# A change to a kernel

A Trainium2 kernel in raw Bass. Each change is traced through the code before it is run; then its result is given, and at the end why.

## The inputs

From the reference program:

~~~python
D_MODEL = 1024
BATCH = 1
SEQ = 256
DEPTH = 2
CHUNK = 64
N_A = DEPTH // 2
N_B = DEPTH - N_A
RET_HEADS = 4
RET_DK = D_MODEL // RET_HEADS
RET_DV = 2 * RET_DK
RET_V = RET_HEADS * RET_DV
MLA_HEADS = 8
QK_NOPE = 128
QK_ROPE = 64
V_HEAD = 128
Q_LORA = 256
KV_LORA = 128
Q_BLOCK = 128
N_EXPERTS = 16
N_GROUPS = 4
EXPERTS_PER_GROUP = N_EXPERTS // N_GROUPS
TOP_K = 2
D_EXPERT = 512
ROPE_THETA = 10000.0
EPS = 1e-6
kernel_name = "yoco_retention_mla_grouped_moe"
_drawn_inputs = setup_inputs
def setup_inputs(seed: int = 0) -> dict:
    key = jax.random.key(seed)
    ks = jax.random.split(key, 32)
    f32 = jnp.float32
    D = D_MODEL
    def nrm(k, shape, fan_in, mult=1.0):
        return jax.random.normal(k, shape, f32) * (mult * fan_in ** -0.5)
    def gain(k, shape):
        return 1.0 + 0.02 * jax.random.normal(k, shape, f32)
    offset = jax.random.randint(ks[2], (BATCH, 1), 0, 4096, dtype=jnp.int32)
    positions = offset + jnp.arange(SEQ, dtype=jnp.int32)[None, :]
    return {
        "x": jax.random.normal(ks[0], (BATCH, SEQ, D), f32),
        "c": jax.random.normal(ks[1], (BATCH, D), f32),
        "positions": positions,
        "w_mod": nrm(ks[3], (DEPTH, D, 6 * D), D, 0.5),
        "b_mod": 0.02 * jax.random.normal(ks[4], (DEPTH, 6 * D), f32),
        "norm_mix": gain(ks[5], (DEPTH, D)),
        "norm_ffn": gain(ks[6], (DEPTH, D)),
        "ret_w_in": nrm(ks[7], (N_A, D, 2 * D + 2 * RET_V), D),
        "ret_w_out": nrm(ks[8], (N_A, RET_V, D), RET_V),
        "w_mod_kv": nrm(ks[9], (D, 2 * D), D, 0.5),
        "b_mod_kv": 0.02 * jax.random.normal(ks[10], (2 * D,), f32),
        "norm_kv": gain(ks[11], (D,)),
        "mla_w_kv_a": nrm(ks[12], (D, KV_LORA + QK_ROPE), D),
        "mla_kv_norm": gain(ks[13], (KV_LORA,)),
        "mla_w_kv_b": nrm(ks[14], (KV_LORA, MLA_HEADS * (QK_NOPE + V_HEAD)), KV_LORA),
        "mla_w_q_a": nrm(ks[15], (N_B, D, Q_LORA), D),
        "mla_q_norm": gain(ks[16], (N_B, Q_LORA)),
        "mla_w_q_b": nrm(ks[17], (N_B, Q_LORA, MLA_HEADS * (QK_NOPE + QK_ROPE)), Q_LORA),
        "mla_w_o": nrm(ks[18], (N_B, MLA_HEADS * V_HEAD, D), MLA_HEADS * V_HEAD),
        "router_w": nrm(ks[19], (D, N_EXPERTS), D),
        "router_b": 0.01 * jax.random.normal(ks[20], (N_EXPERTS,), f32),
        "moe_w_gate": nrm(ks[21], (DEPTH, N_EXPERTS, D, D_EXPERT), D),
        "moe_w_up": nrm(ks[22], (DEPTH, N_EXPERTS, D, D_EXPERT), D),
        "moe_w_down": nrm(ks[23], (DEPTH, N_EXPERTS, D_EXPERT, D), D_EXPERT),
        "final_norm": gain(ks[24], (D,)),
    }
def setup_inputs(seed=0):
    import zlib
    import numpy as np
    out = dict(_drawn_inputs(seed))
    spreads = {}
    factors = {'b_mod_kv': 4.69,
     'norm_kv': 8.0,
     'mla_kv_norm': 8.0,
     'mla_q_norm': 8.0,
     'final_norm': 2.86}
    for name, (base, spread) in spreads.items():
        noise = np.random.default_rng([zlib.crc32(name.encode()), seed]).standard_normal(out[name].shape)
        drawn = base * np.exp(spread * noise) if base else spread * noise
        out[name] = __import__('jax').numpy.asarray(drawn.astype(out[name].dtype))
    for name, factor in factors.items():
        out[name] = (out[name] * factor).astype(out[name].dtype)
    return out
~~~

## The kernel

This version passes the check below. Parts that the changes do not touch are left out, as marked.

~~~python
from contextlib import ExitStack
import numpy as np
import concourse.bass as bass
from concourse import mybir
F32 = mybir.dt.float32
I32 = mybir.dt.int32
ALU = mybir.AluOpType
ACT = mybir.ActivationFunctionType
AX = mybir.AxisListType
P = 128
D = 1024
KT = D // P
SEQ = 256
TT = SEQ // P
# ... lines 15 to 17 left out
HALF = ROPE // 2
QL, KVL = 256, 128
NE, NG, EG = 16, 4, 4
DE = 512
PAIRS = NE // 2
SLOTS = 64
ROUNDS = SEQ // SLOTS
# ... lines 25 to 27 left out
C_IDENT = 0
C_TRI = C_IDENT + P
C_ONES = C_TRI + P
C_SLOT = C_ONES + P
C_EARLIER = C_SLOT + SLOTS
C_SUM4 = C_EARLIER + EG * EG
# ... lines 34 to 40 stand in the diff
    i = np.arange(P)
    c[:, C_IDENT:C_IDENT + P] = np.eye(P)
    c[:, C_TRI:C_TRI + P] = i[:, None] < i[None, :]
# ... lines 44 to 49 stand in the diff
    j = np.arange(EG)
    c[:, C_EARLIER:C_EARLIER + EG * EG] = np.where(j[None, :] < j[:, None], -np.finfo(np.float32).tiny, 0).reshape(-1)
    c[:, C_FREQ] = 10000.0 ** (-i / P)
    c[:, C_FREQ + 1] = np.tile(10000.0 ** (-i[:HALF] / HALF), P // HALF)
    n = np.arange(SEQ)
    for h in range(RH):
        g = np.log1p(-(2.0 ** (-5.0 - h)))
        d = n[None, :] - i[:, None]
        c[:, C_DECAY + h * SEQ:C_DECAY + (h + 1) * SEQ] = np.where(d >= 0, np.exp(g * np.maximum(d, 0)), 0) * RDK ** -0.5
    return c
# ... lines 60 to 62 left out
MOD_COL = {0: 0, 1: 48, 2: 96}
# ... lines 64 to 79 left out
STREAM = [("mod", 0), ("mod", 1), ("win", 0), ("win", 1), ("win", 2), ("mod", 2), ("mod", 3)]
# ... lines 81 to 95 left out
N_RET = len(STREAM)
# ... lines 97 to 99 left out
MLA_AT = N_RET + 6 * PAIRS - OUTSIDE
MLA_ITEMS = ["kva", "qa", "kvb", "qb", "wo0", "wo1"]
AT = {item: i for i, item in enumerate(STREAM)}
AT.update({(name, 0): MLA_AT + i for i, name in enumerate(MLA_ITEMS)})
def build_kernel(nc, t, out):
    with ExitStack() as ctx:
        def sb(name, shape, dt=F32):
            return ctx.enter_context(nc.sbuf_tensor(name, shape, dt))
        def sem(name):
            return ctx.enter_context(nc.semaphore(name))
# ... lines 110 to 113 left out
        acc = sb("acc", [P, TT, D])
        gate = sb("gate", [P, 4, D])
        part = sb("part", [P, 2, D])
        cst = sb("cst", [P, C_ALL])
# ... lines 118 to 132 left out
        modc = sb("modc", [P, 112])
        scale = sb("scale", [P, 5, KT])
# ... lines 135 to 140 left out
        score = sb("score", [P, TT, NE])
        biased = sb("biased", [P, TT, NE])
        cmp1 = sb("cmp1", [P, TT * NG * EG * EG])
        cmp2 = sb("cmp2", [P, TT * NG * EG * EG])
        chosen = sb("chosen", [P, TT, NE])
        rank = sb("rank", [P, TT * NE])
# ... lines 147 to 159 stand in the diff
            at[0] += n
            assert at[0] <= ARENA, at[0]
            return arena[:, at[0] - n:at[0]]
        trig = take(1024).rearrange("p (w f s) -> p w f s", w=2, f=2)
# ... lines 164 to 173 left out
        at[0] = spare
# ... lines 175 to 178 left out
        on, sg = acc[:, :, 0:512], acc[:, :, 512:1024]
# ... lines 180 to 186 left out
        at[0] = kept
        xgT = take(1024).rearrange("p (k s) -> p k s", s=P)
        sil = take(DE)
        hid = take(DE)
        hidT = take(DE).rearrange("p (k s) -> p k s", s=P)
# ... lines 192 to 199 stand in the diff
        oT = hnT
        small = take(14)
# ... lines 202 to 215 left out
        bank = [ctx.enter_context(nc.psum_tensor(f"bank{i}", [P, 512], F32)) for i in range(8)]
        mla_bank = bank[4:] + bank[:4]
        att_bank = [mla_bank[7], mla_bank[0], mla_bank[5]]
        ident = cst[:, C_IDENT:C_IDENT + P]
# ... lines 220 to 225 stand in the diff
            return ring[:, i % RING, :]
        kr_w = slot(MLA_AT)[:, 2048:4096].rearrange("p (f k n) -> p f k n", f=2, k=KT)
        qr_w = slot(MLA_AT + 3)[:, 3072:4096].rearrange("p (f k n) -> p f k n", f=2, k=2)
        landed = [[sem(f"landed{f}_{i}") for i in range(RING)] for f in range(2)]
        spare_in = [sem(f"spare_in{i}") for i in range(2)]
        wo_used = sem("wo_used")
        gains_in, gains_turned, gcol_copied = (sem(n) for n in ("gains_in", "gains_turned", "gcol_copied"))
        x_in = [sem(f"x_in{i}") for i in range(TT)]
        small_in, pos_in, cst_in, decay_in, gb_in, fn_in, router_in = (
            sem(n) for n in ("small_in", "pos_in", "cst_in", "decay_in", "gb_in", "fn_in", "router_in"))
# ... lines 236 to 239 left out
        squares, meansq, roots, y_ready = (sem(n) for n in ("squares", "meansq", "roots", "y_ready"))
# ... lines 241 to 250 left out
        mix_done, h_prod, h_ready = sem("mix_done"), sem("h_prod"), sem("h_ready")
# ... lines 252 to 255 left out
        logits, sig_ready, chosen_ready, ranked, bounds_ready = (
# ... lines 257 to 259 left out
        wr_cleared, logit_parts, parts_copied = sem("wr_cleared"), sem("logit_parts"), sem("parts_copied")
        rope_w = sem("rope_w")
        ck_raw, kr_raw, qa_raw, lat_sq, lat_ms, lat_root, lat_norm, lat_turned, ckT_ready, qaT_ready = (
            sem(n) for n in ("ck_raw", "kr_raw", "qa_raw", "lat_sq", "lat_ms", "lat_root", "lat_norm",
                             "lat_turned", "ckT_ready", "qaT_ready"))
        kv_done, kv_act, kv_dve, qb_done, qb_act, qb_dve, kr_mult, kr_ready, qr_mult, qr_ready = (
            sem(n) for n in ("kv_done", "kv_act", "kv_dve", "qb_done", "qb_act", "qb_dve", "kr_mult",
                             "kr_ready", "qr_mult", "qr_ready"))
        att_masked, att_top = sem("att_masked"), sem("att_top")
# ... lines 269 to 278 stand in the diff
            def step(self, eng, ins):
                self.n += 1
                ins.then_inc(self.s, 1)
                eng.wait_ge(self.s, self.n)
        block = ctx.enter_context(nc.Block())
        @block.sync
        def _(sp):
# ... lines 286 to 308 left out
            def load(i, src, halves=(0, 1)):
                if len(src.shape) == 4:
                    dst = slot(i).rearrange("p (a k n) -> p a k n", a=2, k=2)
# ... lines 312 to 315 left out
                dst = slot(i)[:, 0:k * n].rearrange("p (k n) -> p k n", k=k)
# ... lines 317 to 327 left out
            def released(i):
                kind, n = STREAM[i] if i < N_RET else (MLA_ITEMS[i - MLA_AT], 0)
# ... lines 330 to 339 left out
            def first(kind, n, halves=(0, 1)):
# ... lines 341 to 349 left out
            for r in range(EARLY):
                first("win", r, (1,))
            for i in range(AT[("win", EARLY)], N_RET):
# ... lines 353 to 358 stand in the diff
                    released(base - RING + j)
                    load(base + j, matrix(l, 0, j))
                if l == 0:
                    sp.wait_ge(o_done, 2 * RH)
                else:
                    sp.wait_ge(att_o, MH)
                sp.dma_start(down0.rearrange("p (a k) n -> p a k n", a=2), matrix(l, 0, 4)).then_inc(spare_in[0], 16)
                last = matrix(l, 0, 5)
                sp.dma_start(down1[0], last[:, 0]).then_inc(spare_in[1], 16)
# ... lines 368 to 426 left out
                with sp.Fori(4, PAIRS) as pair:
                    begun = sp.value_load(bounds[l][0:1, bass.ds(pair, 1)], min_val=1, max_val=ROUNDS * PAIRS * (l + 1))
                    reload(base + 14, pair, begun)
                if l == 0:
                    total = sp.value_load(bounds[l][0:1, PAIRS:PAIRS + 1], min_val=PAIRS, max_val=ROUNDS * PAIRS * (l + 1))
# ... lines 432 to 437 stand in the diff
            sp.wait_ge(stored, 16 * TT)
        @block.tensor
        def _(pe):
            def arrived(i, extra=None, halves=(0, 1)):
                v = 16 * (i // RING + 1)
                for f in halves:
                    pe.wait_ge(landed[f][i % RING], v if extra is None else extra * 16 + v)
            def keep_warm(n, b):
                for _ in range(n):
                    pe.matmul(bank[b][:], ones, cst[:, 0:512], start=True, stop=True)
# ... lines 448 to 651 left out
            def experts(l):
                n = 1 + 2 * l
                def turn_h(tt, f):
                    for j in range(4):
                        k = 4 * f + j
                        at = bank[(5, 6, 7, 4)[2 * tt + f]][:, j * P:(j + 1) * P]
                        if tt == 1 and f == 1 and j >= 2:
                            at = bank[6][:, (j - 2) * P:(j - 1) * P]
# ... lines 660 to 690 left out
                pe.wait_ge(chosen_ready, l + 1)
                for tt in range(TT):
                    ins = pe.matmul(bank[7][:, 0:NE], ones, chosen[:, tt, :], start=(tt == 0), stop=(tt == 1))
# ... lines 694 to 719 stand in the diff
                                here(0, 1)
                                here(1, 1)
                                pe.wait_ge(S["xg_act"], u + 1)
# ... lines 723 to 725 left out
                            if k == KT // 2 - 1:
                                ins.then_inc(S["gate_half"], 1)
                        ins.then_inc(S["gate_done"], 1)
# ... lines 729 to 753 left out
                        up(0, range(KT)).then_inc(S["up_done"], 1)
                        up(1, range(KT // 2))
                        turn_hidden(0)
# ... lines 757 to 763 stand in the diff
                        down(1, 0)
                        here(4, 1)
                        here(5, 1)
# ... lines 767 to 776 stand in the diff
                    pe.wait_ge(spare_in[i], 16 * (i + 1) * (2 * l + use))
                def here0(j, f):
# ... lines 779 to 782 left out
                def w0(j, k):
# ... lines 784 to 786 left out
                def here2(j, f):
# ... lines 788 to 791 left out
                def w2(j, k):
                    if j >= 2:
                        return in_ring(base + 8 + j, j, k)
                    return gate0[:, k, :] if j == 0 else gate1[k // 4][:, k % 4, :]
                def in_ring(i, j, k):
# ... lines 797 to 811 stand in the diff
            def item(name, k):
                i = AT[(name, 0)]
                arrived(i)
# ... lines 815 to 940 left out
        def _(act):
            A = act.activation
# ... lines 943 to 950 left out
            def late_loads():
# ... lines 952 to 954 left out
                act.dma_start(br[:], t["router_b"].unsqueeze(0).to_broadcast([P, NE])).then_inc(router_in, 16)
                for i, (l, g) in enumerate(((0, 2), (0, 5), (1, 2), (1, 5))):
                    act.dma_start(gate[:, i, :], t["b_mod"][l:l + 1, g * D:(g + 1) * D].to_broadcast([P, D])).then_inc(gb_in, 16)
            def squares_of(n):
                m = n // 2
                if m:
                    l = m - 1
                    total = act.value_load(bounds[l][0:1, PAIRS:PAIRS + 1], min_val=PAIRS, max_val=ROUNDS * PAIRS * (l + 1))
                for tt in range(TT):
# ... lines 964 to 970 stand in the diff
            def modulate(n, dst, which, shift):
                for b in (1, 3):
                    act.wait_ge(y_turned, 2 * n + b + 1)
                    for f in range(2):
                        k = 2 * b + f
                        A(dst[:, k, :], bank[4 + b][:, f * SEQ:(f + 1) * SEQ], ACT.Identity,
                          bias=modc[:, shift + k:shift + k + 1],
                          scale=scale[:, which, k:k + 1]).then_inc(xn_act, 1)
# ... lines 979 to 987 left out
            def modulate_half(f):
# ... lines 989 to 991 left out
                for k in (4 * f + 2, 4 * f + 3):
                    A(xnT[:, k, :], xnT[:, k, :], ACT.Identity, bias=modc[:, k:k + 1],
                      scale=scale[:, 0, k:k + 1]).then_inc(xn_act, 1)
# ... lines 995 to 1029 left out
            def experts(l):
                n = 1 + 2 * l
                def root_of(tt, sq, bias):
                    act.wait_ge(rt_sq, 3 * l + sq)
                    A(root[:, tt:tt + 1], msq[:, sq - 1:sq], ACT.Sqrt, bias=bias, scale=1.0 / D).then_inc(rt_root, 1)
                def copy_turned(b, q):
                    act.wait_ge(h_turned, 4 * l + q + 1)
                    A(xnT[:, 4 * (q % 2):4 * (q % 2) + 4, tok(q // 2)], bank[b][:].rearrange("p (k s) -> p k s", k=4), ACT.Copy).then_inc(ht_act, 1)
                act.wait_ge(h_ready, 4 * l + 2)
                A(y[:, 0, :], h[:, 0, :], ACT.Square, accum_out=msq[:, 0:1]).then_inc(rt_sq, 1)
                root_of(0, 1, eps[:])
                if l == 0:
                    act.wait_ge(fixed_done, 1)
                    A(fixed[:], bank[4][:, 0:NE], ACT.Copy).then_inc(fixed_copied, 1)
                act.wait_ge(h_ready, 4 * l + 3)
                A(y[:, 1, 0:512], h[:, 1, 0:512], ACT.Square, accum_out=msq[:, 1:2]).then_inc(rt_sq, 1)
                copy_turned(5, 0)
                copy_turned(6, 1)
                act.wait_ge(h_ready, 4 * l + 4)
                A(y[:, 1, 512:1024], h[:, 1, 512:1024], ACT.Square, accum_out=msq[:, 2:3]).then_inc(rt_sq, 1)
                act.wait_ge(rstd_ready, 3 * l + 2)
                root_of(1, 3, msq[:, 3:4])
                act.wait_ge(h_turned, 4 * l + 4)
                A(xnT[:, 6:8, tok(1)], bank[6][:, 0:2 * P].rearrange("p (k s) -> p k s", k=2), ACT.Copy).then_inc(ht_act, 1)
# ... lines 1054 to 1076 stand in the diff
            modulate(2, hnT, 4, MOD_COL[2])
            modulate(2, xnT, 2, MOD_COL[1])
            act.wait_ge(fixed_done, 2)
            A(fixed[:], mla_bank[7][:, 0:NE], ACT.Copy).then_inc(fixed_copied, 1)
            for tt in range(TT):
                act.wait_ge(ck_raw, 1)
                A(cn[:, tt, :], mla_bank[4][:, tt * KVL:(tt + 1) * KVL], ACT.Square, accum_out=msq[:, tt:tt + 1]).then_inc(lat_sq, 1)
# ... lines 1084 to 1127 left out
        def _(dve):
# ... lines 1129 to 1308 left out
            for w, b in VECS:
                c = MOD_COL[w] + KT * b
                n = ROWV.index((w, b))
                src = bank[6][:, 0:64].rearrange("p (k r) -> p r k", k=KT)[:, n:n + 2]
                bias = (gcol[:, :, 0:2] if w == 2 else cols[:, :, 1 + 6 * w + b:3 + 6 * w + b]).rearrange("p k v -> p v k")
# ... lines 1314 to 1319 left out
            for w in range(2):
                n = ROWV.index((w, 3))
                src = bank[6][:, 64:128].rearrange("p (k r) -> p r k", k=KT)[:, n:n + 2]
                own.step(dve, dve.tensor_tensor(ffn_n[:, w], src, cols_n[:, :, 4 + 6 * w:6 + 6 * w].rearrange("p k v -> p v k"), ALU.add))
            def router_prep(l):
# ... lines 1325 to 1329 left out
                dve.tensor_reduce(shifted[:], moved.rearrange("p k e -> p e k"), AX.X, ALU.add).then_inc(prep_ready, 1)
            router_prep(0)
            gate_store(len(MODV) - 1, 1)
            def mixed(l, banks):
                def weighted(i):
                    tt, n = i // 2, i % 2
                    s = slice(n * 512, (n + 1) * 512)
                    dve.wait_ge(mix_done, 4 * l + i + 1)
# ... lines 1338 to 1348 stand in the diff
                dve.tensor_scalar(msq[:, 3:4], msq[:, 1:2], 1.0 / D, EPS, ALU.mult, ALU.add).then_inc(rstd_ready, 1)
                weighted(3)
# ... lines 1351 to 1358 stand in the diff
                dve.tensor_copy(xnT[:, 0:4, tok(1)], bank[7][:].rearrange("p (k s) -> p k s", k=4)).then_inc(ht_dve, 1)
                dve.wait_ge(h_turned, 4 * l + 4)
                dve.tensor_copy(xnT[:, 4:6, tok(1)], bank[4][:, 0:2 * P].rearrange("p (k s) -> p k s", k=2)).then_inc(ht_dve, 1)
# ... lines 1362 to 1391 left out
                own.step(dve, dve.tensor_scalar(grank[:], grank[:], 1.0, None, ALU.is_lt))
                dve.scalar_tensor_tensor(chosen[:].rearrange("p t (g e) -> p (t g) e", g=NG),
# ... lines 1394 to 1403 stand in the diff
                own.step(dve, dve.tensor_tensor(over, most[0:1, 0, :].unsqueeze(2).to_broadcast([1, PAIRS, ROUNDS - 1]),
                                                cst[0:1, C_OVER:C_OVER + ROUNDS - 1].unsqueeze(1).to_broadcast([1, PAIRS, ROUNDS - 1]), ALU.is_gt))
                own.step(dve, dve.tensor_reduce(most[0:1, 1, :], over, AX.X, ALU.add))
                own.step(dve, dve.tensor_tensor_scan(boundf[:, 1:PAIRS + 1], cst[0:1, C_ONES:C_ONES + PAIRS], most[0:1, 1, :], boundf[:, 0:1],
# ... lines 1408 to 1443 stand in the diff
                        s = slice(f * 256, (f + 1) * 256)
                        dve.wait_ge(S["up_done"], u * 2 + f + 1)
                        dve.tensor_tensor(hid[:, s].rearrange("p (k j) -> p j k", k=2), bank[1 + f][:, 0:256].rearrange("p (j k) -> p j k", k=2),
# ... lines 1447 to 1467 stand in the diff
            experts(0)
            normed(2)
# ... lines 1470 to 1538 left out
        def _(pool):
            pool.memset(cpad[:].rearrange("p k n -> p (k n)"), 0.0).then_inc(cpad_cleared, 1)
            pool.memset(wr[:].rearrange("p k n -> p (k n)"), 0.0).then_inc(wr_cleared, 1)
            for n in range(8):
                pool.wait_ge(rope_mult, n + 1)
                r, b = n // 2, n % 2
                dst = (qT, kT)[r % 2]
                k = 4 * (r // 2) + 2 * b
                pool.tensor_tensor(dst[:, k, :], prod[:, 0, 0:SEQ], prod[:, 1, SEQ:2 * SEQ], ALU.subtract)
                pool.tensor_tensor(dst[:, k + 1, :], prod[:, 1, 0:SEQ], prod[:, 0, SEQ:2 * SEQ], ALU.add).then_inc(rope_done, 1)
            def into_h(s):
                for i in range(3):
                    tt, n = i // 2, i % 2
                    c = slice(n * 512, (n + 1) * 512)
                    pool.wait_ge(h_prod, 4 * s + i + 1)
                    pool.tensor_tensor(h[:, tt, c], h[:, tt, c], acc[:, tt, c], ALU.add).then_inc(h_ready, 1)
            def router_rows(l):
                for tt in range(TT):
# ... lines 1557 to 1564 stand in the diff
            for f in range(2):
                src = kva[:, :, KVL + f * HALF:KVL + (f + 1) * HALF]
                pool.tensor_copy(kr_w[:, f].rearrange("p k (c n) -> p k c n", c=4),
                                 src.unsqueeze(2).to_broadcast([P, KT, 4, HALF])).then_inc(rope_w, 1)
# ... lines 1569 to 1578 left out
            for g in range(4):
                q = slice(32 * g, 32 * g + 32)
                pool.tensor_tensor(krT[q, g, 0, :], mprod[q, 0, 0:SEQ], mprod[q, 1, SEQ:2 * SEQ], ALU.subtract)
                pool.tensor_tensor(krT[q, g, 1, :], mprod[q, 1, 0:SEQ], mprod[q, 0, SEQ:2 * SEQ], ALU.add).then_inc(kr_ready, 1)
            pool.wait_ge(qr_mult, 4)
            pool.tensor_tensor(qrT[:, 0, :, :].rearrange("p g s -> p (g s)"), mprod[:, 0, :], mprod[:, 3, :], ALU.subtract).then_inc(qr_ready, 1)
# ... lines 1585 to 1590 stand in the diff
def kernel(**inputs):
# ... lines 1592 to 1598 stand in the diff
    out = nc.dram_tensor("out", (1, SEQ, D), F32, kind="ExternalOutput").ap()
    build_kernel(nc, args, out)
    r = run(nc, [{f"in_{name}": a for name, a in arrays.items()}], core_ids=[0])
    return r.results[0]["out"]
~~~

## The check

Each version is built for the chip and then run in the instruction-level simulator with its race detector on. The run must end, and the outputs must be finite and agree with the reference within bounds. A version can fail by a data race, a semaphore race, a deadlock, NaN or inf, wrong values, a read of memory that it has not written, or a refusal by the build. The simulator fills memory that was never written with NaN and refuses most reads of bytes that still belong to an earlier tile.

## Change 1, to the kernel above

~~~diff
--- before.py
+++ after.py
@@ -34,7 +34,9 @@
 C_ROW = C_SUM4 + NE
 C_FREQ = C_ROW + 2 * P - 1
 C_OVER = C_FREQ + 2
-C_DECAY = C_OVER + ROUNDS - 1
+C_TOKEN = C_OVER + ROUNDS - 1
+C_DECAY = C_TOKEN + TT
+NO_ROW = 1024
 C_ALL = C_DECAY + RH * SEQ
 def constants():
     c = np.zeros((P, C_ALL), np.float32)
@@ -44,6 +46,7 @@
     c[:, C_ONES:C_ONES + P] = 1
     c[:, C_SLOT:C_SLOT + SLOTS] = np.arange(SLOTS) + 1
     c[:, C_OVER:C_OVER + ROUNDS - 1] = SLOTS * np.arange(1, ROUNDS) + 0.5
+    c[:, C_TOKEN:C_TOKEN + TT] = 2 * (i[:, None] + P * np.arange(TT)) - NO_ROW
     for e in range(NE):
         c[e::32, C_SUM4 + e] = 1
     c[:, C_ROW + P - 1] = 1
@@ -147,13 +150,18 @@
         gsum = sb("gsum", [P, TT * NG])
         grank = sb("grank", [P, TT * NG])
         den = sb("den", [P, TT])
-        combine = sb("combine", [P, TT, NE])
+        table = sb("table", [P, TT, 2, NE])
+        combine = table[:, :, 1, :]
+        info = sb("info", [P, 2])
+        row_id = sb("row_id", [P, 1], I32)
+        place_two = sb("place_two", [P, TT, 2])
         place = sb("place", [P, TT, NE])
         most = sb("most", [P, 2, PAIRS])
         bounds = [sb(f"bounds{l}", [P, 16], I32) for l in range(2)]
         boundf = sb("boundf", [1, 16])
         zeros = sb("zeros", [1, 16])
         slot_id = sb("slot_id", [P, SLOTS])
+        slot_last = sb("slot_last", [P, SLOTS])
         arena = sb("arena", [P, ARENA])
         at = [0]
         def take(n):
@@ -192,8 +200,8 @@
         yg = take(D)
         parts = sil[:, 0:SEQ]
         pick = take(256).rearrange("p (t s) -> p t s", t=TT)
-        pickw = take(256).rearrange("p (t s) -> p t s", t=TT)
-        pickwT = take(256).rearrange("p (t s) -> p t s", t=TT)
+        pick_last = take(256).rearrange("p (t s) -> p t s", t=TT)
+        pickT = take(256).rearrange("p (t s) -> p t s", t=TT)
         assert at[0] <= spare
         at[0] = kept
         hnT = take(2048).rearrange("p (k s) -> p k s", s=SEQ)
@@ -220,6 +228,7 @@
         tri = cst[:, C_TRI:C_TRI + P]
         ones = cst[:, C_ONES:C_ONES + P]
         slots0 = cst[:, C_SLOT:C_SLOT + SLOTS]
+        outs = [nc.dram_tensor(f"outs{l}", (2 * SEQ, D), F32, kind="Internal").ap() for l in range(2)]
         def tok(tt):
             return slice(tt * P, (tt + 1) * P)
         def slot(i):
@@ -269,10 +278,12 @@
         att_score, att_max, att_exp, att_prob, prob_turned, probT_ready, att_o, oT_ready = (
             sem(n) for n in ("att_score", "att_max", "att_exp", "att_prob", "prob_turned",
                              "probT_ready", "att_o", "oT_ready"))
-        MOE = ["slots_ready", "picked", "weights_turned", "gathered", "xg_dve", "xg_act", "pickwT_ready", "gate_half", "gate_done", "up_done",
+        MOE = ["slots_ready", "picked", "info_done", "info_ready", "row_ready", "scattered", "gathered", "xg_dve", "xg_act", "gate_half", "gate_done", "up_done",
                "sil_ready", "hid_ready", "hid_turned", "hidT_act", "hidT_dve", "down_done", "yg_ready",
                "comb_done", "h_added"]
         S = {n: sem(n) for n in MOE}
+        placed, table_ready, picked_last, cleared, back_in, back_added, held, row_none = (
+            sem(n) for n in ("placed", "table_ready", "picked_last", "cleared", "back_in", "back_added", "held", "row_none"))
         class Count:
             def __init__(self, s):
                 self.s, self.n = s, 0
@@ -353,6 +364,7 @@
                 kind, n = STREAM[i]
                 released(i - RING)
                 load(i, source(kind, n))
+            sp.dma_start(outs[0], t["zeros"].to_broadcast([2 * SEQ, D])).then_inc(cleared, 16)
             for l in range(2):
                 base = MOE_AT[l]
                 for j in range(4):
@@ -432,6 +444,7 @@
                     for j, kind in enumerate(MLA_ITEMS):
                         freed(j, total)
                         load(MLA_AT + j, source(kind, 0))
+                    sp.dma_start(outs[1], t["zeros"].to_broadcast([2 * SEQ, D])).then_inc(cleared, 16)
             for tt in range(TT):
                 sp.wait_ge(h_ready, 8 + tt + 1)
                 sp.dma_start(out[0, tok(tt), :], acc[:, tt, :]).then_inc(stored, 16)
@@ -694,26 +707,38 @@
                 ins.then_inc(counted, 1)
                 pe.matmul(bank[4][:, 0:TT * NE], tri, chosen[:].rearrange("p t e -> p (t e)"), start=True, stop=False)
                 pe.matmul(bank[4][:, NE:2 * NE], ones, chosen[:, 0, :], start=False, stop=True).then_inc(ranked, 1)
-                keep_warm(3, 5)
+                keep_warm(1, 5)
                 pe.wait_ge(y_ready, 2 * n + 2)
                 pe.wait_ge(bounds_ready, l + 1)
-                def rounds(begin, end, here, w):
+                pe.wait_ge(table_ready, l + 1)
+                if l == 0:
+                    pe.sem_inc(S["info_done"], 1)
+                def rounds(pair, begin, end, here, w, last=False):
+                    chosen_slots = pick_last if last else pick
                     with pe.Fori(begin, end) as u:
-                        pe.wait_ge(S["picked"], u * 2 + 1)
+                        if last:
+                            pe.wait_ge(S["picked"], u)
+                        else:
+                            pe.wait_ge(S["picked"], u + 1)
                         for k in range(KT):
                             for tt in range(TT):
                                 ins = pe.matmul(bank[4 + k // 4][:, (k % 4) * P:(k % 4 + 1) * P],
-                                                y[:, tt, k * P:(k + 1) * P], pick[:, tt, :],
+                                                y[:, tt, k * P:(k + 1) * P], chosen_slots[:, tt, :],
                                                 start=(tt == 0), stop=(tt == TT - 1))
+                                if k == 0 and tt == 0 and not last:
+                                    ins.then_inc(S["comb_done"], 4)
                             if k % 4 == 3:
                                 ins.then_inc(S["gathered"], 1)
-                        pe.wait_ge(S["picked"], u * 2 + 2)
+                        pe.wait_ge(S["yg_ready"], u * 2 + 2)
+                        if last:
+                            for tt in range(TT):
+                                pe.transpose(bank[6][:, tok(tt)], pick_last[:, tt, :], ident)
                         for tt in range(TT):
-                            ins = pe.transpose(bank[6][:, tok(tt)], pickw[:, tt, :], ident)
-                        ins.then_inc(S["weights_turned"], 1)
+                            ins = pe.matmul(bank[6][:, SEQ:SEQ + 4], chosen_slots[:, tt, :], table[:, tt, :, bass.ds(pair * 2, 2)],
+                                            start=(tt == 0), stop=(tt == TT - 1))
+                        ins.then_inc(S["info_done"], 1)
                         here(0, 0)
                         here(1, 0)
-                        pe.wait_ge(S["h_added"], u * 4 + 4 * l + 4)
                         pe.wait_ge(S["xg_dve"], u + 1)
                         for k in range(KT):
                             if k == KT // 2:
@@ -757,7 +782,7 @@
                         up(1, range(KT // 2, KT)).then_inc(S["up_done"], 1)
                         here(4, 0)
                         here(5, 0)
-                        pe.wait_ge(S["pickwT_ready"], u + 1)
+                        pe.wait_ge(S["info_ready"], u + 1)
                         pe.wait_ge(S["hidT_act"], u + 1)
                         down(0, 0)
                         turn_hidden(1)
@@ -767,10 +792,12 @@
                         pe.wait_ge(S["hidT_dve"], u + 1)
                         for n2 in range(2):
                             down(n2, 1).then_inc(S["down_done"], 1)
+                        if not last:
+                            return
                         for n2 in range(2):
-                            pe.wait_ge(S["yg_ready"], u * 2 + n2 + 1)
+                            pe.wait_ge(S["yg_ready"], u * 2 + n2 + 3)
                             for tt in range(TT):
-                                pe.matmul(bank[(2, 3, 0, 1)[2 * n2 + tt]][:], pickwT[:, tt, :],
+                                pe.matmul(bank[(2, 3, 0, 1)[2 * n2 + tt]][:], pickT[:, tt, :],
                                           yg[:, n2 * 512:(n2 + 1) * 512], start=True, stop=True).then_inc(S["comb_done"], 1)
                 base = MOE_AT[l]
                 def outside(i, use):
@@ -797,15 +824,18 @@
                     return slot(i).rearrange("p (k n) -> p k n", k=(KT if j < 4 else 4))[:, k, :]
                 def bound(at, least):
                     return pe.value_load(bounds[l][0:1, at], min_val=least, max_val=ROUNDS * PAIRS * (l + 1))
-                rounds(bound(slice(0, 1), 0) if l else 0, bound(slice(1, 2), 1), here0, w0)
-                rounds(bound(slice(1, 2), 1), bound(slice(2, 3), 1),
+                rounds(0, bound(slice(0, 1), 0) if l else 0, bound(slice(1, 2), 1), here0, w0)
+                rounds(1, bound(slice(1, 2), 1), bound(slice(2, 3), 1),
                        lambda j, f: arrived(base + 4 + j, halves=(f,)), lambda j, k: in_ring(base + 4 + j, j, k))
-                rounds(bound(slice(2, 3), 1), bound(slice(3, 4), 1), here2, w2)
-                with pe.Fori(3, PAIRS) as pair:
+                rounds(2, bound(slice(2, 3), 1), bound(slice(3, 4), 1), here2, w2)
+                with pe.Fori(3, PAIRS - 1) as pair:
                     begin = bound(bass.ds(pair, 1), 1)
                     end = bound(bass.ds(pair + 1, 1), 1)
-                    rounds(begin, end, lambda j, f: arrived(base - 4 + j, pair, (f,)),
+                    rounds(pair, begin, end, lambda j, f: arrived(base - 4 + j, pair, (f,)),
                            lambda j, k: in_ring(base - 4 + j, j, k))
+                pe.wait_ge(picked_last, l + 1)
+                rounds(PAIRS - 1, bound(slice(PAIRS - 1, PAIRS), PAIRS - 1), bound(slice(PAIRS, PAIRS + 1), PAIRS),
+                       lambda j, f: arrived(base - 4 + j, PAIRS - 1, (f,)), lambda j, k: in_ring(base - 4 + j, j, k), last=True)
             experts(0)
             keep_warm(3, 7)
             turn_y(2)
@@ -964,7 +994,7 @@
                     if n == 0:
                         act.wait_ge(x_in[tt], 16)
                     else:
-                        act.wait_ge(S["h_added"], total * 4 + 4 * l + 3 + tt)
+                        act.wait_ge(S["h_added"], total * 4 + tt)
                     A(y[:, tt, :], h[:, tt, :], ACT.Square, accum_out=msq[:, tt:tt + 1]).then_inc(squares, 1)
                     act.wait_ge(meansq, 2 * m + tt + 1)
                     A(root[:, tt:tt + 1], var[:, tt:tt + 1], ACT.Sqrt).then_inc(roots, 1)
@@ -1054,23 +1084,33 @@
                 act.wait_ge(logit_ready, l + 1)
                 A(score[:].rearrange("p t e -> p (t e)"), logit[:].rearrange("p t e -> p (t e)"), ACT.Sigmoid).then_inc(sig_ready, 1)
                 act.wait_ge(bounds_ready, l + 1)
-                with act.Fori(0, PAIRS) as pair:
-                    begin = act.value_load(bounds[l][0:1, bass.ds(pair, 1)], min_val=0, max_val=ROUNDS * PAIRS * (l + 1))
-                    end = act.value_load(bounds[l][0:1, bass.ds(pair + 1, 1)], min_val=1, max_val=ROUNDS * PAIRS * (l + 1))
-                    with act.Fori(begin, end) as u:
-                        act.wait_ge(S["gathered"], u * 2 + 2)
-                        for j in range(4):
-                            k = 4 + j
-                            ins = A(xgT[:, k, :], bank[5][:, tok(j)], ACT.Identity,
-                                    bias=modc[:, MOD_COL[l] + 24 + k:MOD_COL[l] + 25 + k],
-                                    scale=scale[:, 1 + 2 * l, k:k + 1])
-                        ins.then_inc(S["xg_act"], 1)
-                        act.wait_ge(S["weights_turned"], u + 1)
-                        A(pickwT.rearrange("p t s -> p (t s)"), bank[6][:, 0:SEQ], ACT.Copy).then_inc(S["pickwT_ready"], 1)
-                        act.wait_ge(S["gate_done"], u + 1)
-                        A(sil, bank[0][:], ACT.Silu).then_inc(S["sil_ready"], 1)
-                        act.wait_ge(S["hid_turned"], u * 2 + 1)
-                        A(hidT[:, 0:2, :], bank[3][:, 0:SEQ].rearrange("p (k s) -> p k s", k=2), ACT.Copy).then_inc(S["hidT_act"], 1)
+                def round_of(u, last):
+                    act.wait_ge(S["gathered"], u * 2 + 2)
+                    for j in range(4):
+                        k = 4 + j
+                        ins = A(xgT[:, k, :], bank[5][:, tok(j)], ACT.Identity,
+                                bias=modc[:, MOD_COL[l] + 24 + k:MOD_COL[l] + 25 + k],
+                                scale=scale[:, 1 + 2 * l, k:k + 1])
+                    ins.then_inc(S["xg_act"], 1)
+                    act.wait_ge(S["info_done"], u + 2)
+                    act.wait_ge(S["yg_ready"], u * 2 + 2)
+                    act.wait_ge(S["row_ready"], u + l + 2)
+                    if last:
+                        A(pickT.rearrange("p t s -> p (t s)"), bank[6][:, 0:SEQ], ACT.Copy)
+                    for e in range(2):
+                        r = slice(e * 64, (e + 1) * 64)
+                        ins = A(info[r, :], bank[6][r, SEQ + e:SEQ + 4:2], ACT.Copy)
+                    ins.then_inc(S["info_ready"], 1)
+                    act.wait_ge(S["gate_done"], u + 1)
+                    A(sil, bank[0][:], ACT.Silu).then_inc(S["sil_ready"], 1)
+                    act.wait_ge(S["hid_turned"], u * 2 + 1)
+                    A(hidT[:, 0:2, :], bank[3][:, 0:SEQ].rearrange("p (k s) -> p k s", k=2), ACT.Copy).then_inc(S["hidT_act"], 1)
+                def bound(i, least):
+                    return act.value_load(bounds[l][0:1, i:i + 1], min_val=least, max_val=ROUNDS * PAIRS * (l + 1))
+                with act.Fori(bound(0, 0) if l else 0, bound(PAIRS - 1, PAIRS - 1)) as u:
+                    round_of(u, False)
+                with act.Fori(bound(PAIRS - 1, PAIRS - 1), bound(PAIRS, PAIRS)) as u:
+                    round_of(u, True)
             experts(0)
             act.dma_start(gate[:, 0, :], t["final_norm"].unsqueeze(0).to_broadcast([P, D])).then_inc(fn_in, 16)
             squares_of(2)
@@ -1338,11 +1378,6 @@
                     dve.tensor_tensor(acc[:, tt, s], bank[banks[i]][:], gate[:, 2 * l, s], ALU.mult).then_inc(h_prod, 1)
                 for i in range(3):
                     weighted(i)
-                for b in (0, 1, 2, 3):
-                    if b in banks[:3]:
-                        dve.wait_ge(h_prod, 4 * l + banks.index(b) + 1)
-                    if b != banks[3]:
-                        dve.memset(bank[b][:], 0.0).then_inc(S["comb_done"], 1)
                 dve.wait_ge(rt_root, 2 * l + 1)
                 dve.reciprocal(rstd[:, 0:1], root[:, 0:1]).then_inc(rstd_ready, 1)
                 dve.wait_ge(rt_sq, 3 * l + 2)
@@ -1351,8 +1386,6 @@
                 dve.wait_ge(h_prod, 4 * l + 4)
                 s = slice(512, 1024)
                 dve.tensor_tensor(h[:, 1, s], h[:, 1, s], acc[:, 1, s], ALU.add).then_inc(h_ready, 1)
-                if banks[3] < 4:
-                    dve.memset(bank[banks[3]][:], 0.0).then_inc(S["comb_done"], 1)
             def experts(l):
                 n = 1 + 2 * l
                 dve.wait_ge(h_turned, 4 * l + 3)
@@ -1394,10 +1427,10 @@
                                          rank[:].rearrange("p (g e) -> p g e", e=EG), 2.0,
                                          grank[:].unsqueeze(2).to_broadcast([P, G, EG]), ALU.is_lt, ALU.mult).then_inc(chosen_ready, 1)
                 dve.wait_ge(chosen_ready, l + 1)
-                own.step(dve, dve.tensor_tensor(combine[:], score[:], chosen[:], ALU.mult))
-                own.step(dve, dve.tensor_reduce(den[:], combine[:], AX.X, ALU.add))
+                own.step(dve, dve.tensor_tensor(combine, score[:], chosen[:], ALU.mult))
+                own.step(dve, dve.tensor_reduce(den[:], combine, AX.X, ALU.add))
                 own.step(dve, dve.reciprocal(den[:], den[:]))
-                own.step(dve, dve.tensor_tensor(combine[:], combine[:], den[:].unsqueeze(2).to_broadcast([P, TT, NE]), ALU.mult))
+                own.step(dve, dve.tensor_tensor(combine, combine, den[:].unsqueeze(2).to_broadcast([P, TT, NE]), ALU.mult))
                 dve.wait_ge(counted, l + 1)
                 own.step(dve, dve.tensor_reduce(most[0:1, 0, :], bank[7][0:1, 0:NE].rearrange("p (g e) -> p g e", e=2), AX.X, ALU.max))
                 over = cmp1[0:1, 0:PAIRS * (ROUNDS - 1)].rearrange("p (g r) -> p g r", g=PAIRS)
@@ -1408,36 +1441,29 @@
                                                      ALU.add, ALU.add))
                 dve.tensor_copy(bounds[l][0:1, :], boundf[:]).then_inc(bounds_ready, 1)
                 dve.wait_ge(ranked, l + 1)
-                own.step(dve, dve.scalar_tensor_tensor(place[:].rearrange("p t e -> p (t e)"), bank[4][:, 0:2 * NE], 1.0,
-                                                       chosen[:].rearrange("p t e -> p (t e)"), ALU.add, ALU.mult))
-                dve.tensor_copy(slot_id[:], slots0).then_inc(S["slots_ready"], 1)
+                dve.scalar_tensor_tensor(place[:].rearrange("p t e -> p (t e)"), bank[4][:, 0:2 * NE], 1.0,
+                                         chosen[:].rearrange("p t e -> p (t e)"), ALU.add, ALU.mult).then_inc(placed, 1)
+                for tt in range(TT):
+                    ins = dve.scalar_tensor_tensor(table[:, tt, 0, :], rank[:, tt * NE:(tt + 1) * NE], cst[:, C_TOKEN + tt:C_TOKEN + tt + 1],
+                                                   chosen[:, tt, :], ALU.add, ALU.mult)
+                ins.then_inc(table_ready, 1)
                 dve.wait_ge(bounds_ready, l + 1)
+                if l == 0:
+                    dve.sem_inc(S["yg_ready"], 2)
+                    dve.sem_inc(S["h_added"], 1)
                 def into_h(u):
                     for i in range(4):
                         n2, tt = i // 2, i % 2
                         a = h[:, tt, n2 * 512:(n2 + 1) * 512]
-                        dve.wait_ge(S["comb_done"], u * 4 + 4 * l + i + 1)
+                        dve.wait_ge(S["comb_done"], u * 4 + i + 1)
                         dve.tensor_tensor(a, bank[(2, 3, 0, 1)[i]][:], a, ALU.add).then_inc(S["h_added"], 1)
-                if l == 0:
-                    dve.wait_ge(S["comb_done"], 4)
-                def round_of(u, pair):
-                    dve.wait_ge(S["slots_ready"], PAIRS * l + pair + u + 1)
-                    four = [P, TT, 2, SLOTS]
-                    v, vw = (x.rearrange("p t (e s) -> p t e s", e=2) for x in (pick, pickw))
-                    dve.tensor_tensor(v, slot_id[:].unsqueeze(1).unsqueeze(1).to_broadcast(four),
-                                      place[:, :, bass.ds(pair * 2, 2)].unsqueeze(3).to_broadcast(four),
-                                      ALU.is_equal).then_inc(S["picked"], 1)
-                    dve.wait_ge(S["picked"], u * 2 + 1)
-                    dve.tensor_tensor(vw, v, combine[:, :, bass.ds(pair * 2, 2)].unsqueeze(3).to_broadcast(four),
-                                      ALU.mult).then_inc(S["picked"], 1)
-                    dve.tensor_scalar(slot_id[:], slot_id[:], float(SLOTS), None, ALU.add).then_inc(S["slots_ready"], 1)
-                    if isinstance(pair, int):
-                        dve.wait_ge(y_ready, 2 * n + 2)
-                    into_h(u)
+                def round_of(u, last):
                     dve.wait_ge(S["gathered"], u * 2 + 1)
                     for k in range(4):
                         ins = dve.tensor_scalar(xgT[:, k, :], bank[4][:, tok(k)], scale[:, 1 + 2 * l, k:k + 1],
                                                 modc[:, MOD_COL[l] + 24 + k:MOD_COL[l] + 25 + k], ALU.mult, ALU.add)
+                        if k == 0 and not last:
+                            ins.then_inc(S["h_added"], 4)
                     ins.then_inc(S["xg_dve"], 1)
                     dve.wait_ge(S["sil_ready"], u + 1)
                     for f in range(2):
@@ -1447,21 +1473,22 @@
                                           sil[:, s].rearrange("p (j k) -> p j k", k=2), ALU.mult).then_inc(S["hid_ready"], 1)
                     dve.wait_ge(S["hid_turned"], u * 2 + 2)
                     dve.tensor_copy(hidT[:, 2:4, :], bank[4][:, 0:SEQ].rearrange("p (k s) -> p k s", k=2)).then_inc(S["hidT_dve"], 1)
+                    dve.wait_ge(S["info_ready"], u + 1)
+                    dve.wait_ge(S["scattered"], u * 16 + 16 * (l + 1))
                     for n2 in range(2):
                         s = slice(n2 * 512, (n2 + 1) * 512)
                         dve.wait_ge(S["down_done"], u * 2 + n2 + 1)
-                        dve.tensor_tensor(yg[:, s], bank[6 + n2][:], gate[:, 2 * l + 1, s], ALU.mult).then_inc(S["yg_ready"], 1)
-                begin = dve.value_load(bounds[l][0:1, 0:1], min_val=0, max_val=ROUNDS * PAIRS * (l + 1)) if l else 0
-                with dve.Fori(begin, dve.value_load(bounds[l][0:1, 1:2], min_val=1, max_val=ROUNDS * PAIRS * (l + 1))) as u:
-                    round_of(u, 0)
-                with dve.Fori(1, PAIRS) as pair:
-                    begin = dve.value_load(bounds[l][0:1, bass.ds(pair, 1)], min_val=1, max_val=ROUNDS * PAIRS * (l + 1))
-                    end = dve.value_load(bounds[l][0:1, bass.ds(pair + 1, 1)], min_val=1, max_val=ROUNDS * PAIRS * (l + 1))
-                    dve.tensor_copy(slot_id[:], slots0).then_inc(S["slots_ready"], 1)
-                    with dve.Fori(begin, end) as u:
-                        round_of(u, pair)
-                total = dve.value_load(bounds[l][0:1, PAIRS:PAIRS + 1], min_val=PAIRS, max_val=ROUNDS * PAIRS * (l + 1))
-                into_h(total)
+                        dve.scalar_tensor_tensor(yg[:, s], bank[6 + n2][:], info[:, 1:2], gate[:, 2 * l + 1, s],
+                                                 ALU.mult, ALU.mult).then_inc(S["yg_ready"], 1)
+                    if last:
+                        dve.wait_ge(back_added, 8 * (l + 1))
+                        into_h(u)
+                def bound(i, least):
+                    return dve.value_load(bounds[l][0:1, i:i + 1], min_val=least, max_val=ROUNDS * PAIRS * (l + 1))
+                with dve.Fori(bound(0, 0) if l else 0, bound(PAIRS - 1, PAIRS - 1)) as u:
+                    round_of(u, False)
+                with dve.Fori(bound(PAIRS - 1, PAIRS - 1), bound(PAIRS, PAIRS)) as u:
+                    round_of(u, True)
                 if l == 0:
                     own.step(dve, dve.tensor_copy(boundf[:, 0:1], boundf[:, PAIRS:PAIRS + 1]))
             mixed(0, (0, 1, 2, 3))
@@ -1557,8 +1584,75 @@
                     pool.wait_ge(rstd_ready, 3 * l + 1 + 2 * tt)
                     pool.tensor_scalar(y[:, tt, :].rearrange("p (k j) -> p j k", k=KT), h[:, tt, :].rearrange("p (j k) -> p j k", k=KT),
                                        rstd[:, tt:tt + 1], None, ALU.mult).then_inc(y_ready, 1)
+            def experts(l):
+                def hold(s, value):
+                    pool.wait_ge(s, value)
+                    pool.sem_inc(held, 1)
+                def pick_of(dst, slots, places):
+                    for tt in range(TT):
+                        for e in range(2):
+                            ins = pool.tensor_scalar(dst[:, tt, e * SLOTS:(e + 1) * SLOTS], slots,
+                                                     places[:, tt, e:e + 1], None, ALU.is_equal)
+                    return ins
+                def scatter(src):
+                    pool.indirect_dma_start(out=outs[l], out_offset=bass.IndirectOffsetOnAxis(ap=row_id[:, 0:1], axis=0), in_=src,
+                                            in_offset=None, bounds_check=2 * SEQ - 1, oob_is_err=False).then_inc(S["scattered"], 16)
+                def bound(at, least):
+                    return pool.value_load(bounds[l][0:1, at], min_val=least, max_val=ROUNDS * PAIRS * (l + 1))
+                pool.tensor_scalar(row_id[:], ones[:, 0:1], float(NO_ROW), None, ALU.mult).then_inc(S["row_ready"], 1)
+                if l == 0:
+                    pool.memset(yg, 0.0).then_inc(S["row_ready"], 1)
+                pool.wait_ge(cleared, 16 * (l + 1))
+                pool.wait_ge(bounds_ready, l + 1)
+                pool.wait_ge(placed, l + 1)
+                pick_of(pick_last, slots0, place[:, :, NE - 2:NE]).then_inc(picked_last, 1)
+                pool.tensor_scalar(slot_last[:], slots0, float(SLOTS), None, ALU.add).then_inc(S["slots_ready"], 1)
+                with pool.Fori(0, PAIRS - 1) as pair:
+                    begin = bound(bass.ds(pair, 1), 0)
+                    end = bound(bass.ds(pair + 1, 1), 1)
+                    hold(S["slots_ready"], PAIRS * l + pair + begin + 1)
+                    hold(S["info_done"], begin + 1)
+                    pool.tensor_copy(slot_id[:], slots0)
+                    pool.tensor_copy(place_two[:], place[:, :, bass.ds(pair * 2, 2)]).then_inc(S["slots_ready"], 1)
+                    with pool.Fori(begin, end) as u:
+                        hold(S["slots_ready"], PAIRS * l + pair + u + 2)
+                        hold(S["info_done"], u + 1)
+                        pick_of(pick, slot_id[:], place_two).then_inc(S["picked"], 1)
+                        hold(S["picked"], u + 1)
+                        pool.tensor_scalar(slot_id[:], slot_id[:], float(SLOTS), None, ALU.add).then_inc(S["slots_ready"], 1)
+                        hold(S["row_ready"], u + l + 2)
+                        hold(S["yg_ready"], u * 2 + 2)
+                        scatter(yg)
+                        hold(S["scattered"], u * 16 + 16 * (l + 1))
+                        hold(S["info_ready"], u + 1)
+                        pool.tensor_scalar(row_id[:], info[:, 0:1], float(NO_ROW), None, ALU.add).then_inc(S["row_ready"], 1)
+                first = bound(slice(PAIRS - 1, PAIRS), PAIRS - 1)
+                hold(S["row_ready"], first + l + 2)
+                hold(S["yg_ready"], first * 2 + 2)
+                scatter(yg)
+                hold(S["scattered"], first * 16 + 16 * (l + 1))
+                pool.tensor_scalar(row_id[:], ones[:, 0:1], float(NO_ROW), None, ALU.mult).then_inc(row_none, 1)
+                pool.wait_ge(row_none, l + 1)
+                for f, dst in enumerate((acc, part)):
+                    pool.dma_start(dst[:], outs[l].rearrange("(t p f) n -> f p t n", p=P, f=2)[f]).then_inc(back_in, 16)
+                pool.wait_ge(back_in, 32 * (l + 1))
+                for n in range(2):
+                    for tt in range(TT):
+                        c = slice(n * 512, (n + 1) * 512)
+                        for f, src in enumerate((acc, part)):
+                            pool.tensor_tensor(h[:, tt, c], h[:, tt, c], src[:, tt, c], ALU.add).then_inc(back_added, 1)
+                            pool.wait_ge(back_added, 8 * l + 4 * n + 2 * tt + f + 1)
+                with pool.Fori(bound(slice(PAIRS - 1, PAIRS), PAIRS - 1), bound(slice(PAIRS, PAIRS + 1), PAIRS)) as u:
+                    hold(S["info_done"], u + 2)
+                    pick_of(pick_last, slot_last[:], place[:, :, NE - 2:NE]).then_inc(S["picked"], 1)
+                    hold(S["picked"], u + 1)
+                    pool.tensor_scalar(slot_last[:], slot_last[:], float(SLOTS), None, ALU.add).then_inc(S["slots_ready"], 1)
+                    hold(S["slots_ready"], PAIRS * l + PAIRS + u + 1)
+                    pool.sem_inc(S["row_ready"], 1)
+                    scatter(part[:, 0, :])
             into_h(0)
             router_rows(0)
+            experts(0)
             kva = slot(MLA_AT)[:, 0:KT * 192].rearrange("p (k n) -> p k n", k=KT)
             for f in range(2):
                 pool.wait_ge(landed[f][MLA_AT % RING], 16 * (MLA_AT // RING + 1))
@@ -1585,6 +1679,7 @@
             pool.tensor_tensor(qrT[:, 1, :, :].rearrange("p g s -> p (g s)"), mprod[:, 1, :], mprod[:, 2, :], ALU.add).then_inc(qr_ready, 1)
             into_h(1)
             router_rows(1)
+            experts(1)
 _INS = ["x", "c", "positions", "w_mod", "b_mod", "norm_mix", "norm_ffn", "ret_w_in", "ret_w_out", "w_mod_kv",
         "b_mod_kv", "norm_kv", "mla_w_kv_a", "mla_kv_norm", "mla_w_kv_b", "mla_w_q_a", "mla_q_norm", "mla_w_q_b",
         "mla_w_o", "router_w", "router_b", "moe_w_gate", "moe_w_up", "moe_w_down", "final_norm"]
@@ -1592,7 +1687,7 @@
     import concourse.bacc as bacc
     from concourse.bass_utils import run_bass_kernel_spmd as run
     nc = bacc.Bacc("TRN2", target_bir_lowering=False, num_devices=1, dynamic_dma_scratch_size=1024)
-    arrays = {"constants": constants()}
+    arrays = {"constants": constants(), "zeros": np.zeros((1, D), np.float32)}
     arrays.update({name: np.ascontiguousarray(inputs[name]) for name in _INS})
     args = {name: nc.dram_tensor(f"in_{name}", a.shape, mybir.dt.from_np(a.dtype), kind="ExternalInput").ap()
             for name, a in arrays.items()}
~~~

### Trace

1. The diff, hunk by hunk.
- Constants: `C_TOKEN` columns hold `2*token - 1024`; `NO_ROW = 1024`.
- SBUF: `table` (with `combine` as its second half), `info`, `row_id` (int32), `place_two`, `slot_last`; `pick_last` and `pickT` replace `pickw` and `pickwT`.
- DRAM `outs[l]` of shape [512, 1024]; new semaphores.
- SP: two broadcast DMAs of `zeros` into `outs`, on `cleared`.
- PE: `rounds` gains `pair` and `last`, an info matmul into `bank[6][:, 256:260]`, and loses the `h_added` wait; the combine runs only when `last`.
- ACT: `h_added` wait value, `info` copies, loop split.
- DVE: bank memsets removed, `table` written, picks removed, `yg` scaled by `info[:, 1:2]`, `into_h` only when `last`.
- Pool: new `experts` with picks, scatter, read-back and adds into `h`.
- Host: input `zeros`.

2. Counts on `h_added`. The seed is 1. A round that is not last adds 4 from the `k == 0` instruction; a last round adds 4 in `into_h`. With 8 rounds the total is 33. ACT waits `total*4 + tt` = 32 and 33. The order in `into_h` is (n2, tt) = (0,0), (0,1), (1,0), (1,1), giving 30, 31, 32, 33. Tile 0 is complete at 32 and tile 1 at 33, so the waits match.

3. Counts on `comb_done`. The memset increments are gone. Rounds 0 to 6 add 4 each, 28 in all. `into_h(7)` waits 29 to 32, met by the four combine matmuls. In layer 1 `u` continues from 8 and the same form holds.

4. Counts on `picked`, `info_done`, `slots_ready`. After the pick of non-last round u, `picked` is u+1, which PE waits for. In the last loop the pool increments in trip u for the following trip, and PE waits for u: at u=7 the value 7 stands already, and `picked_last` covers the first `pick_last`. `info_done` is seeded 1 and reaches u+2 after round u; the pool holds u+1 before it rewrites `pick`, which covers the gather and info matmuls of round u-1, since the Trainium skill's "TensorE: Matmul & The Clock Gate" states that matmuls complete in program order. `slots_ready`, layer 0: `slot_last` gives 1; pair 0 holds 1, copy gives 2; u=0 holds 2, add gives 3; pair 1 with begin 1 holds 3. After pair 6: 1+7+7 = 15; the last trip adds 1 and holds 8+7+1 = 16. Layer 1 starts at 17 and holds 8+0+8+1 = 17. All are met exactly.

5. Counts on `row_ready`, `scattered`, `yg_ready`. Layer 0 starts with 2 on `row_ready`; trip u holds u+2 and ends at u+3. The last trip's `sem_inc` gives 10 at u=7; layer 1 adds 1, and u=8 holds 8+1+2 = 11. `scattered`: trip u holds 16(u+1). The scatter after the loop gives 128, which DVE at u=7 needs. The last-loop scatter gives 144; layer 1 at u=8 needs 128+32 = 160, after its own first scatter. Is there a cycle? PE round u needs `yg_ready` 2u+2 from DVE round u-1, which needs `scattered` 16u from pool trip u-1, which needs `yg_ready` 2u. No cycle forms, so no deadlock follows from the printed waits.

6. Values. `table[:, tt, 0, :]` is `(rank + 2*token - 1024) * chosen`; adding 1024 gives row `2*token + rank`, with rank 0 or 1 for a chosen expert by `is_lt 2.0`. An empty slot sums to 0 and gives row 1024, above `bounds_check` 511, and is skipped. The four info columns are (row e0, row e1, weight e0, weight e1); the slice `SEQ+e:SEQ+4:2` picks row and weight of expert e for partitions 64e to 64e+63. The read-back `(t p f)` gives row 256t + 2p + f, which equals `2*token + f`. The arithmetic is consistent.

7. Bank 6. The info matmul waits `yg_ready` 2u+2, after DVE read banks 6 and 7. ACT reads after `info_done` u+2. `down(0, 0)` follows `info_ready` u+1. The transposes at columns 0:256 do not accumulate, and the info group opens with `start`. Closed by those three waits.

8. The removed PE wait on `h_added`. The gate and up matmuls and `turn_hidden(0)` of a second last round, or of layer 1, write banks 0 to 3 after `xg_dve` u+1, which DVE raises from an instruction queued after `into_h`. That increment orders the bank reads only if DVE completion runs in order; this is plausible for one in-order queue and is left as a minor risk.

9. `pick_last` against its earlier users. It is taken from the arena after `at[0] = kept`, the same start as `hnT` (2048 columns): 1024+512+512+512+1024 = 3584 precede `pick`, so the picks lie beyond `hnT`; what else aliases them is left out. The pool writes it after `placed`, late in the routing. `yg` is different: `pool.memset(yg, 0.0)` runs directly after `router_rows(0)`, with no wait of its own. `router_rows` waited on `rstd_ready`, which follows `h_ready` and so the end of the mixer. The aliases of `yg` are in lines left out; `parts` lies in `sil`, not `yg`.

10. Neighbours on the pool, `slot_id`. In trip u: `tensor_scalar(slot_id, slot_id, ...)`, then at the next pair `hold(slots_ready)` precedes the copy. `place_two` is rewritten after `hold(picked)` of the earlier trip. The copy into `slot_id` carries no increment itself; the next instruction's increment does. Each core serves its own partitions in order, so this holds on the chip.

11. Neighbours on ACT, `info`. ACT writes after `yg_ready` 2u+2 and `row_ready` u+l+2, covering both readers of round u-1. At u=0 both values come from seeds and the memset. The pool reads after `info_ready`. Closed.

12. `row_id` in the last loop. It is set to 1024 after `hold(scattered)` and guarded by `row_none`. The last-loop `scatter(part[:, 0, :])` is followed by no pool wait on `scattered`. With one last round it raises `scattered` from 128 to 144, and nobody waits for 144. This DMA reads `row_id` and `part[:, 0, :]`. The next write of `row_id` is the first line of `experts(1)`, with no wait on `scattered` before it. The next pool wait is `hold(scattered, 160)` at u=8, after another scatter has been issued on the same semaphore. So the write of `row_id` in layer 1 is ordered after the DMA only by issue order. The Trainium skill's "DMA: Bandwidth & Descriptors" states that the completion semaphore is the ordering a kernel has. Any reuse of `part` between the layers has the same gap; those lines are left out.

13. The same gap touches `outs[0]`, which is not used again, and in layer 1 no `hold` on `scattered` follows the final scatter. With several last rounds, DVE at u+1 waits for the scatter of trip u, so only the final one stays loose.

14. Legality. The indirect DMA is issued from the pool, as required. The pool touches no PSUM. The pool's `is_equal` with a pointer scalar, the int32 output from fp32, the register-indexed matmul operand and `return` inside `pe.Fori` depend on the builder; the Trainium skill does not say. Two `then_inc` calls never fall on one instruction.

15. Weighing. Counts and values agree, so deadlock and wrong values are unlikely. The access with no closing line is the trailing scatter's read of `row_id` and `part` against later writes, present on every schedule although harmless in time. A refusal at build is possible but not shown. The forecast is a data race, with a pass as the next likeliest outcome if the offset read is treated as done at issue.

Verdict before the run: it fails with a data race (chance of passing: 36 in 100).

### Result

The version failed with a data race.

~~~text
RaceCondition: Serialization hazard (Pool instruction with Q7 core 2 reading SBUF partitions 32-47 then Pool instruction with Q7 core 0 reading SBUF partitions 32-47): the earlier instruction completes at semaphore $225 >= 144 and engine Pool has only waited for $225 >= 128 when the current instruction issues; two Q7 cores both reading, or both writing, the same 16 SBUF partitions at the same time can corrupt data and hang the Pool engine (seen on trn2 hardware). Make the Pool engine wait for the earlier instruction's completion before it issues the current one.
Earlier instruction:
I-4988 :  PL DMACopy out=[dt.float32@outs0_set:[[1024, 512], [1, 1024]]] in=[dt.float32@part_set:[[2048, 128], [1, 1024]], dt.int32@row_id_set:[[1, 128], [1, 1]], R[Pool_val_511_4986]] queue=qPoolDynamic mode=Copy oob_is_err=False cce_op=AluOpType.bypass single_packet=False ant_dge_precooked=False  update:S[scattered]+=16
Current instruction:
I-5005 :  PL TensorTensor out=[dt.float32@xnT_set+66048:[[2048, 32], [1, 256]]] in=[dt.float32@acc_set+65536:[[2048, 32], [1, 256]], dt.float32@acc_set+66304:[[2048, 32], [1, 256]]] op=AluOpType.subtract 
~~~

## Trying a fix

Step 12 found it: the Pool passes `hold(S["scattered"], first * 16 + 16 * (l + 1))` at 128, then the last-loop `scatter(part[:, 0, :])` (I-4988) ends at 144 unawaited, so I-5005, on `q` from partition 32, lets core 0 meet core 2. The Pool must wait in each trip, which also separates successive last scatters.

~~~diff
--- before.py
+++ after.py
@@ -1651,4 +1651,5 @@
                     pool.sem_inc(S["row_ready"], 1)
                     scatter(part[:, 0, :])
+                    hold(S["scattered"], u * 16 + 16 * (l + 2))
             into_h(0)
             router_rows(0)
~~~

At u=7 in layer 0 the new wait is 112+32=144, exactly the trailing scatter's full count; in layer 1 a last trip gives 16u+48, again every scatter issued. The scatter depends on nothing later, so no deadlock follows. The wait also precedes the rewrite of `row_id` and the rope adds. What remains is a fault hidden behind this one: another engine's later write of `part`, in left-out lines, or a count in layer 1. A pass is more likely than not. Chance of passing: 69 in 100.

The patched version passed the check.

The run confirms 144 in layer 0 and a reachable count in layer 1; it was not run on a chip. The patch cures the fault, giving up the overlap of a last-loop scatter with later Pool work. "The Pool must wait in each trip" is too strong: one wait after the loop would close the reported pair. The wait in each trip is needed only where there are several last rounds, to keep the scatters of successive trips apart. The forecast's write of `part` is a guess at left-out lines.

## Why change 1 failed

The rule is the message's: two Pool instructions in which different Q7 cores both read, or both write, the same 16 partitions need a wait for the earlier one's completion between them, whatever buffers they touch. The operands of I-4988 start at partition 0, so core 2 serves partitions 32 to 47; those of I-5005 start at partition 32, so core 0 serves them. The original kernel had the `krT` lines too, but its printed Pool code had no DMA before them. The message reports corruption and hangs on trn2; no chip run is shown.

The trace in hindsight. Step 12 found the right loose instruction but the wrong partner: it blamed the `row_id` write in `experts(1)`, while the reported pair is read against read, with the printed `krT` subtract. The patched version's wait also closes that `row_id` gap and step 13's final scatter.

Step 13's claim that with several last rounds "only the final one stays loose" does not hold. The Pool issues the next trip's scatter without waiting, and its increments can help fill the count for which DVE waits at u+1.

Step 15's "harmless in time" weighs only later writes. Step 10's premise "Each core serves its own partitions in order" suits `slot_id`, whose operands start at partition 0, but not an operand that starts at partition 32. The counts of steps 2 to 5 recompute correctly. The patched version keeps the lines doubted in steps 8, 9 and 14, and the check accepts them; step 9 rested on left-out aliases.

To carry over. When a change leaves a Pool instruction, such as an indirect DMA, without a Pool wait for its completion, compute its completion value and find the Pool wait that reaches it. Among the Pool instructions before that wait, look for any in which a different Q7 core reads, or writes, the same 16 partitions as the earlier one does, even if the two share no buffer. In a compute instruction the cores are counted from the start partition of the operand, so operands that start at different partitions are the sign to look for.
